# A change to a kernel

A Trainium2 kernel in Tile. Each change is traced through the code before it is run; then its result is given, and at the end why.

## The inputs

From the reference program:

~~~python
D_MODEL = 2048
BATCH = 1
SEQ = 256
DEPTH = 2
N_MEM = 256
N_MIXERS = 2
N_DIFF_LAYERS = (DEPTH + 1) // 2
N_MLA_LAYERS = DEPTH // 2
ROPE_THETA = 500000.0
Q_BLOCK = 128
EPS = 1e-6
DA_HEAD_DIM = 128
DA_HEADS = D_MODEL // (2 * DA_HEAD_DIM)
DA_ROT = DA_HEAD_DIM // 4
MLA_NOPE = 128
MLA_ROPE = 64
MLA_V = 128
MLA_HEADS = D_MODEL // MLA_V
MLA_Q_LORA = D_MODEL // 4
MLA_KV_LORA = D_MODEL // 4
CA_HEADS = 4
CA_HEAD_DIM = 128
D_FF = 4 * D_MODEL
kernel_name = "hybrid_diffattn_mla_memxattn_sqrelu"
_drawn_inputs = setup_inputs
def setup_inputs(seed: int = 0) -> dict:
    key = jax.random.key(seed)
    ks = jax.random.split(key, 22)
    D = D_MODEL
    return {
        "x": _normal(ks[0], (BATCH, SEQ, D), 1.0),
        "mem": _normal(ks[1], (BATCH, N_MEM, D), 1.0),
        "positions": jnp.broadcast_to(jnp.arange(SEQ, dtype=jnp.int32), (BATCH, SEQ)),
        "attn_norm": _gain(ks[2], (DEPTH, D)),
        "cross_norm": _gain(ks[3], (DEPTH, D)),
        "mlp_norm": _gain(ks[4], (DEPTH, D)),
        "mem_norm": _gain(ks[5], (D,)),
        "final_norm": _gain(ks[6], (D,)),
        "da_wqkv": _normal(ks[7], (N_DIFF_LAYERS, D, 3 * D), D ** -0.5),
        "da_lambda": _normal(ks[8], (N_DIFF_LAYERS, 4, DA_HEAD_DIM), 0.1),
        "da_subln": _gain(ks[9], (N_DIFF_LAYERS, 2 * DA_HEAD_DIM)),
        "da_wo": _normal(ks[10], (N_DIFF_LAYERS, D, D), D ** -0.5),
        "mla_wdown": _normal(ks[11], (N_MLA_LAYERS, D, MLA_Q_LORA + MLA_KV_LORA + MLA_ROPE), D ** -0.5),
        "mla_q_norm": _gain(ks[12], (N_MLA_LAYERS, MLA_Q_LORA)),
        "mla_kv_norm": _gain(ks[13], (N_MLA_LAYERS, MLA_KV_LORA)),
        "mla_wuq": _normal(ks[14], (N_MLA_LAYERS, MLA_Q_LORA, MLA_HEADS * (MLA_NOPE + MLA_ROPE)), MLA_Q_LORA ** -0.5),
        "mla_wukv": _normal(ks[15], (N_MLA_LAYERS, MLA_KV_LORA, MLA_HEADS * (MLA_NOPE + MLA_V)), MLA_KV_LORA ** -0.5),
        "mla_wo": _normal(ks[16], (N_MLA_LAYERS, MLA_HEADS * MLA_V, D), (MLA_HEADS * MLA_V) ** -0.5),
        "ca_wq": _normal(ks[17], (DEPTH, D, CA_HEADS * CA_HEAD_DIM), D ** -0.5),
        "ca_wkv": _normal(ks[18], (DEPTH, D, 2 * CA_HEADS * CA_HEAD_DIM), D ** -0.5),
        "ca_wo": _normal(ks[19], (DEPTH, CA_HEADS * CA_HEAD_DIM, D), (CA_HEADS * CA_HEAD_DIM) ** -0.5),
        "mlp_wup": _normal(ks[20], (DEPTH, D, D_FF), D ** -0.5),
        "mlp_wdown": _normal(ks[21], (DEPTH, D_FF, D), D_FF ** -0.5),
    }
def setup_inputs(seed=0):
    import zlib
    import numpy as np
    out = dict(_drawn_inputs(seed))
    spreads = {}
    factors = {'cross_norm': 8.0,
     'mlp_norm': 2.703,
     'mem_norm': 8.0,
     'final_norm': 2.789,
     'da_subln': 3.83,
     'mla_q_norm': 8.0,
     'mla_kv_norm': 8.0}
    for name, (base, spread) in spreads.items():
        noise = np.random.default_rng([zlib.crc32(name.encode()), seed]).standard_normal(out[name].shape)
        drawn = base * np.exp(spread * noise) if base else spread * noise
        out[name] = __import__('jax').numpy.asarray(drawn.astype(out[name].dtype))
    for name, factor in factors.items():
        out[name] = (out[name] * factor).astype(out[name].dtype)
    return out
~~~

## The kernel

This version passes the check below. Parts that the changes do not touch are left out, as marked.

~~~python
import math
from contextlib import ExitStack
import numpy as np
import concourse.bass as bass
import concourse.tile as tile
from concourse import mybir
from concourse._compat import with_exitstack
F32 = mybir.dt.float32
F32R = mybir.dt.float32r
I32 = mybir.dt.int32
AF = mybir.ActivationFunctionType
ALU = mybir.AluOpType
AX = mybir.AxisListType
P = 128
D = 2048
S = 256
NT = 2
# ... lines 18 to 23 stand in the diff
SC_MLA = 1.0 / math.sqrt(192)
SC_CA = 1.0 / math.sqrt(128)
DA_ROT, MLA_ROPE = 32, 64
NF = DA_ROT // 2 + MLA_ROPE // 2
G_ATTN, G_CROSS, G_MLP, G_MEM, G_Q, G_KV, G_SUB, NG = 0, 32, 64, 96, 112, 116, 120, 122
C_ID, C_MASK, C_FREQ, NC_ = 0, 128, 256, 256 + NF
@with_exitstack
def trunk(ctx, tc, x, xT, mem, memT, positions, gcols, gfinal, lam_vecs, consts, W, out):
    nc = tc.nc
    def pool(name, bufs, space=None):
# ... lines 34 to 40 stand in the diff
    small = pool("small", 6)
    ps_mm = pool("ps_mm", 4, bass.MemoryType.PSUM)
    ps_ax = pool("ps_ax", 4, bass.MemoryType.PSUM)
    serial = [0]
    def nm(s):
        serial[0] += 1
        return f"{s}_{serial[0]}"
    def unit():
        return units.tile([P, 2, 4, S], F32R, tag="unit", name=nm("unit"))
    def half_unit():
        return units.tile([P, 2, 2, S], F32R, tag="half", name=nm("half"), bufs=3)
# ... lines 52 to 57 stand in the diff
        tc.keep_in_program_order(nc.sync.dma_start(dst, src))
    stream = []
    def raw_tile():
        return wraw.tile([P, 4 * CH], F32, tag="raw", name=nm("raw"))
    def split_weights(src, width, pieces=2, loads=1):
        raw = raw_tile()
        n = 4 * width
        m = n // loads
        for i in range(loads):
            load(raw[:, i * m : (i + 1) * m], src[:, i * m : (i + 1) * m])
        m = n // pieces
        halves = []
        for i in range(pieces):
            at = i * m % (n // 2)
            if at == 0:
                halves.append([whalf.tile([P, 2 * CH], F32R, tag=tag, name=nm(tag)) for tag in ("whi", "wlo")])
# ... lines 74 to 79 left out
    ready = []
# ... lines 81 to 95 left out
    def matmul_chunk(acts, width=CH, turns=False):
        ps = [bank("mm") for _ in range(NT)]
        n = len(acts)
        def part(u, h, hi, lo, t):
            o = ps[t][:, :width]
            a = acts[u]
            for k in range(2):
                kk = 2 * h + k
                first = u == 0 and kk == 0
                last = u == n - 1 and kk == 3
                ah = a[:, 0, kk, t * P : (t + 1) * P]
# ... lines 107 to 133 stand in the diff
    maskr = keep.tile([P, P], F32R, name="maskr")
    mhalf = keep.tile([P, 1], F32, name="mhalf")
    nc.vector.memset(mhalf, -0.5)
    def split(dst, t, src):
        n = src.shape[1]
        hi = dst[:, 0, :n, t * P : (t + 1) * P]
        nc.scalar.copy(hi, src)
        nc.vector.tensor_tensor(dst[:, 1, :n, t * P : (t + 1) * P], src, f32(hi), ALU.subtract)
    def scaled(src, cols):
        tmp = work.tile([P, 4, P], F32, tag="xg", name=nm("xg"))
        nc.vector.tensor_tensor(tmp, src, cols.unsqueeze(2).broadcast_to([P, 4, P]), ALU.mult)
# ... lines 145 to 154 stand in the diff
            for i in (k, k + 1):
                raw, hi, gain = rows[:, i], dst[:, 0, i], g[:, gcol + 4 * u + i : gcol + 4 * u + i + 1]
                nc.scalar.activation(hi, raw, AF.Copy, scale=gain)
                nc.vector.scalar_tensor_tensor(dst[:, 1, i], raw, gain, f32(hi), ALU.mult, ALU.subtract)
        return dst
    def sum_squares(acc, src):
        junk = work.tile([P, CH], mybir.dt.bfloat16, tag="junk", name=nm("junk"), bufs=1)
        nc.scalar.activation(junk[:, : src.shape[1]], src, AF.Square, accum_out=acc)
    def rsqrt_mean(ss, n, count, extra=None):
        r = small.tile([P, 4], F32, tag="rs", name=nm("rs"))
        nc.vector.tensor_scalar(r[:, :n], ss, 1.0 / count, EPS, ALU.mult, ALU.add)
        nc.gpsimd.tensor_tensor(r[:, :n], r[:, :n], mhalf.broadcast_to([P, n]), ALU.pow)
        return r
    def row_norm(ss, count):
        tot = small.tile([P, 1], F32, tag="tot", name=nm("tot"))
        nc.vector.tensor_reduce(tot, ss, AX.X, ALU.add)
        return rsqrt_mean(tot, 1, count)
    def times(r, c, keep_name):
        o = small.tile([P, 1], F32, tag="times", name=nm(keep_name))
        nc.vector.tensor_scalar(o, r, c, None, ALU.mult)
        return o
    class Stream:
        def __init__(self, gcol):
            self.gcol = gcol
# ... lines 179 to 190 stand in the diff
    def add_residual(t, c, ps):
# ... lines 192 to 198 stand in the diff
        a, b = view[:, :, 0:half], view[:, :, half : 2 * half]
        c = cos.unsqueeze(1).broadcast_to([P, heads, half])
        s = sin.unsqueeze(1).broadcast_to([P, heads, half])
        m = [work.tile([P, heads, half], F32, tag=f"rope{i}", name=nm("rope"), padded_shape=[P, 4, 32], bufs=1) for i in range(2)]
        n = [work.tile([P, heads, half], F32, tag=f"rope{i + 2}", name=nm("rope"), padded_shape=[P, 4, 32], bufs=1) for i in range(2)]
        e = nc.gpsimd
        e.tensor_tensor(m[0], a, c, ALU.mult)
        e.tensor_tensor(m[1], b, s, ALU.mult)
        e.tensor_tensor(n[0], b, c, ALU.mult)
# ... lines 208 to 219 stand in the diff
        nc.scalar.activation(hi, ps, AF.Copy, scale=scale)
        nc.vector.scalar_tensor_tensor(lo, ps, scale, f32(hi), ALU.mult, ALU.subtract)
    def val(v, half, kb, lo, n):
        return v[:, half, 2 * kb : 2 * kb + 2, :].rearrange("p a b -> p (a b)")[:, lo : lo + n]
    def softmax(sb, n):
        w = CH // n
        nmax = small.tile([P, 4], F32, tag="nmax", name=nm("nmax"))
        ssum = small.tile([P, 4], F32, tag="ssum", name=nm("ssum"))
        pr = work.tile([P, CH], F32, tag="p", name=nm("p"), bufs=3)
        nc.vector.tensor_reduce(nmax[:, :n], sb.rearrange("p (n k) -> p n k", n=n), AX.X, ALU.max, negate=True)
        for i in range(n):
            nc.scalar.activation(
                pr[:, i * w : (i + 1) * w], sb[:, i * w : (i + 1) * w], AF.Exp,
                bias=nmax[:, i : i + 1], accum_out=ssum[:, i : i + 1],
            )
        rs = small.tile([P, 4], F32, tag="rsum", name=nm("rsum"))
        nc.vector.reciprocal(rs[:, :n], ssum[:, :n])
# ... lines 237 to 243 stand in the diff
        return o
    def scores(sb, blocks, nk, t, causal):
        m = len(blocks)
# ... lines 247 to 253 stand in the diff
                qs = slice(t * P, (t + 1) * P)
# ... lines 255 to 271 stand in the diff
                at = (2 * p - heads[0]) * nb
                src = pt[:, at : at + 2 * nb].rearrange("p (h b) q -> p h b q", b=nb)
# ... lines 274 to 335 stand in the diff
            r = rsqrt_mean(ss, 2, S)
            os = work.tile([P, CH], F32, tag="p", name=nm("os"), bufs=3)
            nc.vector.tensor_tensor(
# ... lines 339 to 345 stand in the diff
        plan.extend((name, 4 * c + g, CH) for c in range(4))
    plan_k("da_wqkv", 24)
    for gi in range(1, 4):
        plan_rows("da_wo", gi - 1)
        if gi < 3:
            plan_k("da_wqkv", 12, start=12 * (gi + 1))
    plan_k("ca_wkv0", 4)
    plan_rows("da_wo", 3)
    def plan_cross(l):
        plan_k(f"ca_wq{l}", 4)
# ... lines 356 to 366 stand in the diff
    plan_k("mla_wdown_end", 4, 320)
    def plan_mla(gi):
        plan.append(("mla_uq_rope", gi, 256))
        plan.append(("mla_uq", gi, CH))
        plan.append(("mla_ukv", 2 * gi, CH))
        plan.append(("mla_ukv", 2 * gi + 1, CH))
    plan_mla(0)
    plan_mla(1)
    for gi in range(1, 4):
        plan_rows("mla_wo", gi - 1)
        if gi < 3:
            plan_mla(gi + 1)
# ... lines 379 to 388 left out
    for _ in range(WARM):
        nc.tensor.matmul(idle, blank[:, :P], blank, start=True, stop=True)
    acts = []
# ... lines 392 to 398 left out
    cos = keep.tile([P, NT, NF], F32, name="cos")
    sin = keep.tile([P, NT, NF], F32, name="sin")
# ... lines 401 to 404 left out
    coef = keep.tile([P, 4], F32, name="coef")
# ... lines 406 to 414 left out
        norm.rstd = [row_norm(norm.ss[t], D)[:, 0:1] for t in range(NT)]
# ... lines 416 to 444 left out
    def mem_norm():
        for t in range(NT):
            ss = small.tile([P, 4], F32, tag="ss", name=nm("ss"))
            for c in range(4):
                mt = work.tile([P, CH], F32, tag="xg", name=nm("memrow"), padded_shape=[P, 4 * P])
                load(mt, mem[t * P : (t + 1) * P, c * CH : (c + 1) * CH])
                sum_squares(ss[:, c : c + 1], mt)
            r = row_norm(ss, D)
            k = keep.tile([P, 1], F32, name=nm("memr"))
            nc.vector.tensor_copy(k, r[:, 0:1])
            mem_rstd.append(k)
    def keep2(rs, scale, tag):
        o = []
        for t in range(NT):
            k = small.tile([P, 1], F32, tag=tag, name=nm(tag), bufs=4)
            nc.vector.tensor_scalar(k, rs[t], scale, None, ALU.mult)
# ... lines 461 to 467 stand in the diff
        return mk
    def mem_values(m):
        mv = unit()
        ps = matmul_chunk(m, turns=True)
        for t in range(NT):
            values(ps[t], t, mem_rstd[t], mv)
        return mv
    def project_out(acts_o, gcol):
        nxt = Stream(gcol)
# ... lines 477 to 482 left out
    def project_group(o, nxt=None, each=None):
        for c in range(4):
            ps = matmul_chunk([o])
            if each:
                each(c)
            for t in range(NT):
                add_residual(t, c, ps[t])
                if nxt:
                    nxt.feed(c, t, ps[t])
    def attention(project, attend, mid, gcol):
        held = project(0)
# ... lines 494 to 500 stand in the diff
            if gi < 3:
                held = project(gi + 1)
            mid(gi)
            last = o
        mk = mem_keys(m)
        nxt = Stream(gcol)
        project_group(last, nxt)
        return nxt, m, mk
# ... lines 509 to 520 stand in the diff
        rstd = keep2(norm.rstd, 1.0, "r1")
# ... lines 522 to 535 stand in the diff
                ps = matmul_chunk(hid[b], turns=nxt is not None and c == 3)
                for t in range(NT):
# ... lines 538 to 557 stand in the diff
                da_scales.append(keep2(norm.rstd, SC_DA, "rq"))
                da_scales.append(keep2(norm.rstd, 1.0, "r1"))
                tables()
            r = da_scales[i]
            for t in range(NT):
                heads_T(ps[t], t, r[t], dst, (cos[:, t, :hd], sin[:, t, :hd], 4, hd))
        ps = matmul_chunk(acts)
        for t in range(NT):
            values(ps[t], t, da_scales[1][t], v)
        return q, k, v
# ... lines 568 to 574 stand in the diff
    norm = mlp(0, norm, G_ATTN + 16)
# ... lines 576 to 645 stand in the diff
        return qr, q, k, v
    def attend_latent(held, o):
        qr, q, k, v = held
        attend4(
            lambda h, nk: [
# ... lines 651 to 657 stand in the diff
    down = mlp(1, norm, None)
    gf = f32(unit()).rearrange("p a b c -> p (a b c)")
    load(gf, gfinal)
    ss = [small.tile([P, 4], F32, tag="ss", name=nm("ss")) for _ in range(NT)]
    def finish(c, t, ps):
        cc = slice(c * CH, (c + 1) * CH)
        sum_squares(ss[t][:, c : c + 1], xs[t][:, cc])
        if c < 3:
            nc.gpsimd.tensor_tensor(xs[t][:, cc], xs[t][:, cc], gf[:, cc], ALU.mult)
            return
        r = row_norm(ss[t], D)
        for i in (3, 0, 1, 2):
            cc = slice(i * CH, (i + 1) * CH)
            y = xs[t][:, cc]
            if i == 3:
                nc.vector.scalar_tensor_tensor(y, y, r[:, 0:1], gf[:, cc], ALU.mult, ALU.mult)
            elif i == 2:
                nc.vector.tensor_scalar(y, y, r[:, 0:1], None, ALU.mult)
# ... lines 676 to 682 stand in the diff
    K, N = w.shape
    a = w.reshape(K // CH, 4, P, N // width, width)
# ... lines 685 to 691 stand in the diff
    x = f["x"][0]
    mem = f["mem"][0]
    a["x"] = np.ascontiguousarray(x)
    a["mem"] = np.ascontiguousarray(mem)
    a["xT"] = np.ascontiguousarray(x.T.reshape(16, P, S).transpose(1, 0, 2))
    a["memT"] = np.ascontiguousarray(mem.T.reshape(16, P, S).transpose(1, 0, 2))
    a["positions"] = np.ascontiguousarray(f["positions"][0].reshape(NT, P).T)
    gains = [f["attn_norm"], f["cross_norm"], f["mlp_norm"], f["mem_norm"], f["mla_q_norm"], f["mla_kv_norm"], f["da_subln"]]
    a["gcols"] = np.ascontiguousarray(np.concatenate([v.reshape(-1) for v in gains]).reshape(NG, P).T)
    a["gfinal"] = np.ascontiguousarray(np.broadcast_to(f["final_norm"][None, :], (P, D)))
    a["lam_vecs"] = np.ascontiguousarray(np.broadcast_to(f["da_lambda"][0][None], (P, 4, P)))
# ... lines 703 to 718 left out
    w["mla_uq"] = _pack(uq, (h[:, None] * 192 + d[None, :]).reshape(-1))
    w["mla_uq_rope"] = _pack(uq, (h[:, None] * 192 + 128 + d[None, :64]).reshape(-1), 256)
    kcols = (h[:, None] * 256 + d[None, :]).reshape(4, CH)
    w["mla_ukv"] = _pack(f["mla_wukv"][0], np.concatenate([np.concatenate([kcols[i], kcols[i] + P]) for i in range(4)]))
    w["mla_wo"] = _pack(f["mla_wo"][0])
    for l in range(2):
        w[f"ca_wq{l}"] = _pack(f["ca_wq"][l])
        w[f"ca_wkv{l}"] = _pack(f["ca_wkv"][l])
        w[f"ca_wo{l}"] = _pack(f["ca_wo"][l])
        w[f"mlp_wup{l}"] = _pack(f["mlp_wup"][l])
        w[f"mlp_wdown{l}"] = _pack_down(f["mlp_wdown"][l])
# ... lines 730 to 736 stand in the diff
        return nc.dram_tensor(f"in_{name}_dram", v.shape, mybir.dt.from_np(v.dtype), kind="ExternalInput").ap()
# ... lines 738 to 744 stand in the diff
    from concourse.bass_utils import run_bass_kernel_spmd
    nc, arrays = build(*_layout(inputs))
    r = run_bass_kernel_spmd(nc, [arrays], core_ids=[0])
    return r.results[0]["out_0_dram"].reshape(1, S, D)
~~~

## The check

Each version is built for the chip and then run in the instruction-level simulator with its race detector on. The run must end, and the outputs must be finite and agree with the reference within bounds. A version can fail by a data race, a semaphore race, a deadlock, NaN or inf, wrong values, a read of memory that it has not written, or a refusal by the build. The simulator fills memory that was never written with NaN and refuses most reads of bytes that still belong to an earlier tile. Tile gives a tile its slot at its first write; tiles of one tag take their slots in the order in which the code first writes them, while other ready work may be reordered; a deadlock over slots is found when the kernel is built.

## Change 1, to the kernel above

~~~diff
--- before.py
+++ after.py
@@ -18,6 +18,9 @@
 CH = 512
 EPS = 1e-6
 WARM = 16
+RAWS = 3
+MLP_BLOCKS = 4
+T_EV, T_TURN, T_ROT, T_SM, T_SQ, T_ADD, T_NORM = 2.6, 2.6, 9.0, 6.5, 4.4, 2.2, 4.5
 NEG = -1.0e30
 LAMBDA_INIT = 0.8 - 0.6 * math.exp(-0.3 * 0)
 SC_DA = 1.0 / math.sqrt(128)
@@ -34,7 +37,7 @@
         kw = {"space": space} if space else {}
         return ctx.enter_context(tc.tile_pool(name=name, bufs=bufs, **kw))
     keep = pool("keep", 1)
-    wraw = pool("wraw", 3)
+    wraw = pool("wraw", RAWS)
     whalf = pool("whalf", 4)
     units = pool("units", 10)
     work = pool("work", 2)
@@ -52,6 +55,74 @@
     def bank(tag="ax"):
         p = ps_mm if tag == "mm" else ps_ax
         return p.tile([P, CH], F32, tag=tag, name=nm(tag))
+    clock = [0.0]
+    side = []
+    free_banks = [4]
+    class Task:
+        def __init__(self, gen):
+            self.gen = gen
+            self.done = False
+            self.waits = None
+            self.ready = clock[0]
+            self.serial = serial[0]
+            side.append(self)
+            self.step()
+        def step(self):
+            try:
+                d = next(self.gen)
+            except StopIteration:
+                self.done = True
+                side.remove(self)
+                return
+            if isinstance(d, Task):
+                self.waits = d
+            else:
+                self.waits = None
+                self.ready = clock[0] + d
+        def due(self):
+            if self.waits is not None:
+                if not self.waits.done:
+                    return math.inf
+                self.waits = None
+                self.ready = clock[0]
+            return self.ready
+    def pump():
+        while True:
+            now = [t for t in side if t.due() <= clock[0]]
+            if not now:
+                return
+            min(now, key=lambda t: (t.ready, t.serial)).step()
+    def need(tasks):
+        for task in tasks:
+            while not task.done:
+                nxt = min(side, key=lambda t: (t.due(), t.serial))
+                clock[0] = max(clock[0], nxt.due())
+                nxt.step()
+    class Held:
+        def __init__(self, tile):
+            self.tile = tile
+            self.tasks = []
+        def run(self, gen):
+            self.tasks.append(Task(gen))
+            return self
+        def __getitem__(self, i):
+            return self.tile[i]
+    def side_bank():
+        while not free_banks[0]:
+            yield 0.5
+        free_banks[0] -= 1
+        return bank()
+    def give_back():
+        free_banks[0] += 1
+    def mmul(o, stationary, moving, start, stop):
+        n = 1
+        for d in moving.shape[1:]:
+            n *= d
+        clock[0] += max(0.11, n / 2400 + 0.0133)
+        return nc.tensor.matmul(o, stationary, moving, start=start, stop=stop)
+    def flip(o, src):
+        clock[0] += 0.109
+        nc.tensor.transpose(o, src, ident)
     def f32(ap):
         return ap.bitcast(F32)
     def load(dst, src):
@@ -107,27 +178,33 @@
                 al = a[:, 1, kk, t * P : (t + 1) * P]
                 wh = hi[:, k * width : (k + 1) * width]
                 wl = lo[:, k * width : (k + 1) * width]
-                nc.tensor.matmul(o, ah, wh, start=first, stop=False)
-                nc.tensor.matmul(o, ah, wl, start=False, stop=False)
-                nc.tensor.matmul(o, al, wh, start=False, stop=last)
+                mmul(o, ah, wh, first, False)
+                mmul(o, ah, wl, False, False)
+                mmul(o, al, wh, False, last)
+            pump()
+        def ready_unit(u):
+            need(acts[u].tasks)
         for u in range(n - 2 if turns else n):
             for h, (hi, lo) in enumerate(take()):
+                ready_unit(u)
                 for t in range(NT):
                     part(u, h, hi, lo, t)
         if turns:
             parts = [(u, h, *w) for u in (n - 2, n - 1) for h, w in enumerate(take())]
+            for u in (n - 2, n - 1):
+                ready_unit(u)
             for t in range(NT):
                 for p in parts:
                     part(*p, t)
         return ps
     def mm3(o, sh, sl, mh, ml, start, stop):
-        nc.tensor.matmul(o, sh, mh, start=start, stop=False)
-        nc.tensor.matmul(o, sh, ml, start=False, stop=False)
-        nc.tensor.matmul(o, sl, mh, start=False, stop=stop)
+        mmul(o, sh, mh, start, False)
+        mmul(o, sh, ml, False, False)
+        mmul(o, sl, mh, False, stop)
     const = keep.tile([P, NC_], F32, name="const")
     g = keep.tile([P, NG], F32, name="g")
     pos = keep.tile([P, NT], I32, name="pos")
-    lamv = work.tile([P, 4, P], F32, tag="ev", name="lamv", bufs=3)
+    lamv = work.tile([P, 4, P], F32, tag="ev", name="lamv", bufs=6)
     xs = [keep.tile([P, D], F32, name=f"x{t}") for t in range(NT)]
     ident = const[:, C_ID : C_ID + P]
     identr = keep.tile([P, P], F32R, name="identr")
@@ -145,10 +222,10 @@
         return tmp
     def transpose4(src, pt):
         for k in range(4):
-            nc.tensor.transpose(pt[:, k * P : (k + 1) * P], src[:, k * P : (k + 1) * P], ident)
+            flip(pt[:, k * P : (k + 1) * P], src[:, k * P : (k + 1) * P])
         return pt.rearrange("p (k t) -> p k t", k=4)
     def given_unit(src, u, gcol):
-        dst = unit()
+        dst = Held(unit())
         rows = raw_tile().rearrange("p (k t) -> p k t", t=S)
         for k in (0, 2):
             load(rows[:, k : k + 2], src[:, 4 * u + k : 4 * u + k + 2, :])
@@ -179,12 +256,16 @@
             self.units = {}
             self.ss = [small.tile([P, 4], F32, tag="ss", name=nm("ss")) for _ in range(NT)]
         def feed(self, c, t, ps):
+            if c not in self.units:
+                self.units[c] = Held(unit())
             xc = xs[t][:, c * CH : (c + 1) * CH]
-            if c not in self.units:
-                self.units[c] = unit()
-            pt = transpose4(xc, ps)
-            split(self.units[c], t, scaled(pt, g[:, self.gcol + 4 * c : self.gcol + 4 * c + 4]))
-            sum_squares(self.ss[t][:, c : c + 1], xc)
+            def task():
+                sum_squares(self.ss[t][:, c : c + 1], xc)
+                yield T_ADD
+                pt = transpose4(xc, ps)
+                split(self.units[c], t, scaled(pt, g[:, self.gcol + 4 * c : self.gcol + 4 * c + 4]))
+                yield T_TURN
+            self.units[c].run(task())
         def done(self):
             self.rstd = [row_norm(self.ss[t], D)[:, 0:1] for t in range(NT)]
             return [self.units[c] for c in range(4)]
@@ -192,7 +273,7 @@
         xc = xs[t][:, c * CH : (c + 1) * CH]
         nc.vector.tensor_tensor(xc, xc, ps, ALU.add)
     def evacuate(ps, scale):
-        e = work.tile([P, CH], F32, tag="ev", name=nm("ev"), bufs=3)
+        e = work.tile([P, CH], F32, tag="ev", name=nm("ev"), bufs=6)
         nc.scalar.activation(e[:, : ps.shape[1]], ps, AF.Copy, scale=scale)
         return e
     def rope(view, cos, sin, heads, half):
@@ -208,12 +289,21 @@
         e.tensor_tensor(n[1], a, s, ALU.mult)
         e.tensor_tensor(a, m[0], m[1], ALU.subtract)
         e.tensor_tensor(b, n[0], n[1], ALU.add)
-    def heads_T(ps, t, scale, dst, rot=None):
-        e = evacuate(ps, scale)
-        if rot:
-            cos, sin, heads, half = rot
-            rope(e.rearrange("p (h d) -> p h d", h=heads), cos, sin, heads, half)
-        split(dst, t, transpose4(e, ps))
+    def heads_T(ps, t, scale, dst, rot=None, spare=False):
+        def task():
+            e = evacuate(ps, scale)
+            if rot:
+                cos, sin, heads, half = rot
+                rope(e.rearrange("p (h d) -> p h d", h=heads), cos, sin, heads, half)
+            yield T_ROT if rot else T_EV
+            b = ps
+            if spare:
+                b = yield from side_bank()
+            split(dst, t, transpose4(e, b))
+            if spare:
+                give_back()
+            yield T_TURN
+        dst.run(task())
     def values(ps, t, scale, dst):
         hi = dst[:, 0, 2 * t : 2 * t + 2, :].rearrange("p a b -> p (a b)")
         lo = dst[:, 1, 2 * t : 2 * t + 2, :].rearrange("p a b -> p (a b)")
@@ -237,7 +327,7 @@
         return pr, rs
     def prob_T(src, n, pt):
         for i in range(n):
-            nc.tensor.transpose(pt[:, i * P : (i + 1) * P], src[:, i * P : (i + 1) * P], ident)
+            flip(pt[:, i * P : (i + 1) * P], src[:, i * P : (i + 1) * P])
         o = work.tile([P, 2, CH], F32R, tag="pT", name=nm("pT"), padded_shape=[P, 2, 4 * S])
         nc.scalar.copy(o[:, 0, : n * P], pt[:, : n * P])
         nc.vector.tensor_tensor(o[:, 1, : n * P], pt[:, : n * P], f32(o[:, 0, : n * P]), ALU.subtract)
@@ -247,7 +337,7 @@
         view = sb[:, : m * nk].rearrange("p (m k) -> p m k", m=m)
         masked = causal and nk == P
         if masked:
-            nc.tensor.matmul(view, identr, maskr.unsqueeze(1).broadcast_to([P, m, P]), start=True, stop=False)
+            mmul(view, identr, maskr.unsqueeze(1).broadcast_to([P, m, P]), True, False)
         for b, pairs in enumerate(blocks):
             n = len(pairs)
             for i, (q, qi, mh, ml) in enumerate(pairs):
@@ -255,17 +345,18 @@
                 end = b == m - 1 if masked else not causal
                 mm3(view[:, b], q[:, 0, qi, qs], q[:, 1, qi, qs], mh, ml, i == 0 and not masked, i == n - 1 and end)
             if causal and not masked:
-                nc.tensor.matmul(view[:, b, t * P :], identr, maskr, start=False, stop=True)
-    def attend4(score_pairs, v, dst, causal):
+                mmul(view[:, b, t * P :], identr, maskr, False, True)
+    def attend4(score_pairs, inputs, v, dst, causal):
         pTs = [work.tile([P, 2, 2, 2, S], F32R, tag="pT", name=nm("pT")) for _ in range(2)]
         def probs(t, heads, nk):
-            sb = bank()
+            sb = yield from side_bank()
             scores(sb, [score_pairs(h, nk) for h in heads], nk, t, causal)
             pr, rs = softmax(sb, len(heads))
             nc.vector.tensor_tensor(
                 pr.rearrange("p (h k) -> p h k", k=nk), pr.rearrange("p (h k) -> p h k", k=nk),
                 rs[:, : len(heads)].unsqueeze(2).broadcast_to([P, len(heads), nk]), ALU.mult,
             )
+            yield T_SM
             pt = transpose4(pr, sb)
             nb = nk // P
             for p in range(heads[0] // 2, heads[-1] // 2 + 1):
@@ -274,62 +365,95 @@
                 hi = pTs[p][:, 0, :, :nb, t * P : (t + 1) * P]
                 nc.scalar.copy(hi, src)
                 nc.vector.tensor_tensor(pTs[p][:, 1, :, :nb, t * P : (t + 1) * P], src, f32(hi), ALU.subtract)
-        if causal:
-            probs(0, range(4), P)
-        for p in range(2):
-            for t in range(1 if causal else 0, NT):
-                probs(t, range(2 * p, 2 * p + 2), S)
-        if callable(v):
-            v = v()
-        pos_ = [bank() for _ in range(2)]
-        def weighted(p, i, kb):
+            give_back()
+            yield T_TURN
+        def weighted(po, p, i, kb, passes, first, last):
+            vt = v() if callable(v) else v
             q = slice(kb * P if causal else 0, S)
-            o = pos_[p][:, i * S : (i + 1) * S][:, q]
-            col = (2 * p + i) * P
-            mm3(
-                o, val(v, 0, kb, col, P), val(v, 1, kb, col, P),
-                pTs[p][:, 0, i, kb, q], pTs[p][:, 1, i, kb, q],
-                kb == 0 and (causal or i == 0), kb == 1 and (causal or i == 1),
-            )
-        if not causal:
-            for h in range(4):
-                weighted(h // 2, h % 2, 0)
-        for p in range(2):
-            po = pos_[p]
-            for i in range(2):
-                for kb in (0, 1) if causal else (1,):
-                    weighted(p, i, kb)
+            o = po[:, i * S : (i + 1) * S][:, q]
+            for j, (sv, sp) in enumerate(passes):
+                mmul(
+                    o, val(vt, sv, kb, (2 * p + i) * P, P), pTs[p][:, sp, i, kb, q],
+                    first and j == 0, last and j == len(passes) - 1,
+                )
+        def result(p, po):
             hi = dst[:, 0, 2 * p : 2 * p + 2, :]
             src = po.rearrange("p (h q) -> p h q", h=2)
             nc.scalar.copy(hi, src)
             nc.vector.tensor_tensor(dst[:, 1, 2 * p : 2 * p + 2, :], src, f32(hi), ALU.subtract)
+        PASSES = ((0, 0), (0, 1), (1, 0))
+        def task():
+            for i in inputs:
+                yield i
+            blocks = []
+            if causal:
+                blocks.append(Task(probs(0, range(4), P)))
+                yield 2.7
+            for p in range(2):
+                for t in range(1 if causal else 0, NT):
+                    blocks.append(Task(probs(t, range(2 * p, 2 * p + 2), S)))
+                    yield 1.3
+            for b in blocks:
+                yield b
+            if causal:
+                for p in range(2):
+                    po = yield from side_bank()
+                    for i in range(2):
+                        for kb in range(2):
+                            weighted(po, p, i, kb, PASSES, kb == 0, kb == 1)
+                    result(p, po)
+                    give_back()
+                    yield 1.3
+            else:
+                pos_ = []
+                for p in range(2):
+                    pos_.append((yield from side_bank()))
+                while not v():
+                    yield 0.5
+                for kb, passes in ((0, PASSES), (1, PASSES[:2]), (1, PASSES[2:])):
+                    for p in range(2):
+                        for i in range(2):
+                            weighted(pos_[p], p, i, kb, passes, kb == 0 and i == 0, passes == PASSES[2:] and i == 1)
+                for p in range(2):
+                    result(p, pos_[p])
+                    give_back()
+            yield T_TURN
+        dst.run(task())
     def attend_diff(q, k, v, dst, coef, subcols):
-        for t in range(NT):
-            po = bank()
+        def block(t, heads, out):
             nk = (t + 1) * P
-            for heads in ([(0, 1)] if t == 0 else [(0,), (1,)]):
-                sb = bank()
-                comps = [s for h in heads for s in (2 * h, 2 * h + 1)]
-                scores(sb, [[(q, s, k[:, 0, s, :nk], k[:, 1, s, :nk])] for s in comps], nk, t, True)
-                n = 2 * len(heads)
-                pr, rs = softmax(sb, n)
-                nc.vector.tensor_tensor(rs[:, :n], rs[:, :n], coef[:, :n], ALU.mult)
-                a = work.tile([P, S], F32, tag="a", name=nm("a"))
-                for i in range(len(heads)):
-                    p0 = pr[:, 2 * i * nk : (2 * i + 1) * nk]
-                    p1 = pr[:, (2 * i + 1) * nk : (2 * i + 2) * nk]
-                    ai = a[:, i * nk : (i + 1) * nk]
-                    nc.vector.tensor_scalar(ai, p1, rs[:, 2 * i + 1 : 2 * i + 2], None, ALU.mult)
-                    nc.vector.scalar_tensor_tensor(ai, p0, rs[:, 2 * i : 2 * i + 1], ai, ALU.mult, ALU.add)
-                pT = prob_T(a, 2, sb)
-                nb = nk // P
-                for i, h in enumerate(heads):
-                    for kb in range(nb):
-                        blk = slice((i * nb + kb) * P, (i * nb + kb + 1) * P)
-                        mm3(
-                            po[:, h * S : (h + 1) * S], pT[:, 0, blk], pT[:, 1, blk],
-                            val(v, 0, kb, h * S, S), val(v, 1, kb, h * S, S), kb == 0, kb == nb - 1,
-                        )
+            sb = yield from side_bank()
+            comps = [s for h in heads for s in (2 * h, 2 * h + 1)]
+            scores(sb, [[(q, s, k[:, 0, s, :nk], k[:, 1, s, :nk])] for s in comps], nk, t, True)
+            n = 2 * len(heads)
+            pr, rs = softmax(sb, n)
+            nc.vector.tensor_tensor(rs[:, :n], rs[:, :n], coef[:, :n], ALU.mult)
+            a = work.tile([P, S], F32, tag="a", name=nm("a"))
+            for i in range(len(heads)):
+                p0 = pr[:, 2 * i * nk : (2 * i + 1) * nk]
+                p1 = pr[:, (2 * i + 1) * nk : (2 * i + 2) * nk]
+                ai = a[:, i * nk : (i + 1) * nk]
+                nc.vector.tensor_scalar(ai, p1, rs[:, 2 * i + 1 : 2 * i + 2], None, ALU.mult)
+                nc.vector.scalar_tensor_tensor(ai, p0, rs[:, 2 * i : 2 * i + 1], ai, ALU.mult, ALU.add)
+            yield T_SM + 1
+            pT = prob_T(a, 2, sb)
+            give_back()
+            yield T_TURN
+            if not out:
+                out.append((yield from side_bank()))
+            po = out[0]
+            nb = nk // P
+            for i, h in enumerate(heads):
+                for kb in range(nb):
+                    blk = slice((i * nb + kb) * P, (i * nb + kb + 1) * P)
+                    mm3(
+                        po[:, h * S : (h + 1) * S], pT[:, 0, blk], pT[:, 1, blk],
+                        val(v, 0, kb, h * S, S), val(v, 1, kb, h * S, S), kb == 0, kb == nb - 1,
+                    )
+        def normed(t, blocks, out):
+            for b in blocks:
+                yield b
+            po = out[0]
             ss = small.tile([P, 2], F32, tag="ss2", name=nm("ss2"))
             for h in range(2):
                 sum_squares(ss[:, h : h + 1], po[:, h * S : (h + 1) * S])
@@ -339,7 +463,23 @@
                 os.rearrange("p (h d) -> p h d", h=2), po.rearrange("p (h d) -> p h d", h=2),
                 r[:, 0:2].unsqueeze(2).broadcast_to([P, 2, S]), ALU.mult,
             )
+            yield T_NORM
             split(dst, t, scaled(transpose4(os, po), subcols))
+            give_back()
+            yield T_TURN
+        def task():
+            for i in q.tasks + k.tasks:
+                yield i
+            out = [[], []]
+            b0 = Task(block(0, (0, 1), out[0]))
+            yield 4.0
+            b1 = Task(block(1, (0,), out[1]))
+            n0 = Task(normed(0, [b0], out[0]))
+            yield 4.0
+            b2 = Task(block(1, (1,), out[1]))
+            yield Task(normed(1, [b1, b2], out[1]))
+            yield n0
+        dst.run(task())
     def plan_k(name, n, width=CH, start=0):
         plan.extend((name, start + i, width) for i in range(n))
     def plan_rows(name, g):
@@ -356,11 +496,9 @@
         plan_k(f"ca_wkv{l}", 4, start=4)
         plan_k(f"ca_wo{l}", 4)
     def plan_mlp(l):
-        for b in range(9):
-            if b < 8:
-                plan_k(f"mlp_wup{l}", 8, start=8 * b)
-            if b >= 1:
-                plan_k(f"mlp_wdown{l}", 8, start=8 * (b - 1))
+        for b in range(MLP_BLOCKS):
+            plan_k(f"mlp_wup{l}", 16, start=16 * b)
+            plan_k(f"mlp_wdown{l}", 16, start=16 * b)
     plan_cross(0)
     plan_mlp(0)
     plan_k("mla_wdown", 8, 3 * P)
@@ -461,7 +599,7 @@
             o.append(k)
         return o
     def mem_keys(m):
-        mk = unit()
+        mk = Held(unit())
         ps = matmul_chunk(m)
         for t in range(NT):
             heads_T(ps[t], t, mem_rstd[t], mk)
@@ -494,7 +632,7 @@
         last = None
         m = []
         for gi in range(4):
-            o = unit()
+            o = Held(unit())
             attend(held, o)
             if last is not None:
                 project_group(last, each=(lambda c: m.append(given_unit(memT, c, G_MEM))) if gi == 3 else None)
@@ -509,12 +647,17 @@
     def cross(l, norm, m, mk):
         a = norm.done()
         rq = keep2(norm.rstd, SC_CA, "rq")
-        q = unit()
+        q = Held(unit())
         ps = matmul_chunk(a)
         for t in range(NT):
             heads_T(ps[t], t, rq[t], q)
-        o = unit()
-        attend4(lambda h, nk: [(q, h, mk[:, 0, h, :], mk[:, 1, h, :])], lambda: mem_values(m), o, False)
+        o = Held(unit())
+        mv = []
+        attend4(
+            lambda h, nk: [(q, h, mk[:, 0, h, :], mk[:, 1, h, :])], q.tasks + mk.tasks,
+            lambda: mv[0] if mv else None, o, False,
+        )
+        mv.append(mem_values(m))
         return project_out([o], G_MLP + 16 * l)
     def mlp(l, norm, gnext):
         a = norm.done()
@@ -522,14 +665,18 @@
         hid = {}
         def up(b):
             hid[b] = []
-            for c in range(2):
-                dst = unit()
+            for c in range(4):
+                dst = Held(unit())
                 ps = matmul_chunk(a)
+                def task(t, ps, dst):
+                    r = work.tile([P, CH], F32, tag="ev", name=nm("ev"), bufs=6)
+                    nc.scalar.activation(r, ps, AF.Relu, scale=rstd[t])
+                    nc.gpsimd.tensor_tensor(r, r, r, ALU.mult)
+                    yield T_SQ
+                    split(dst, t, transpose4(r, ps))
+                    yield T_TURN
                 for t in range(NT):
-                    r = work.tile([P, CH], F32, tag="ev", name=nm("ev"), bufs=3)
-                    nc.scalar.activation(r, ps[t], AF.Relu, scale=rstd[t])
-                    nc.gpsimd.tensor_tensor(r, r, r, ALU.mult)
-                    split(dst, t, transpose4(r, ps[t]))
+                    dst.run(task(t, ps[t], dst))
                 hid[b].append(dst)
         def down(b, nxt=None):
             for c in range(4):
@@ -538,20 +685,20 @@
                     add_residual(t, c, ps[t])
                     if nxt is not None:
                         nxt(c, t, ps[t])
-        up(0)
-        for b in range(1, 8):
+        for b in range(MLP_BLOCKS):
             up(b)
-            down(b - 1)
+            if b < MLP_BLOCKS - 1:
+                down(b)
         if gnext is None:
             return down
         nxt = Stream(gnext)
-        down(7, nxt.feed)
+        down(b, nxt.feed)
         return nxt
     da_scales = []
     hooks[2] = first_norm
     hd = DA_ROT // 2
     def project_diff(gi):
-        q, k, v = unit(), unit(), unit()
+        q, k, v = Held(unit()), Held(unit()), unit()
         for i, dst in enumerate((q, k)):
             ps = matmul_chunk(acts)
             if not da_scales:
@@ -568,7 +715,7 @@
     norm, m, mk = attention(
         project_diff,
         lambda h, o: attend_diff(*h, o, coef, gsub),
-        lambda gi: mem_norm() if gi == 2 else None,
+        lambda gi: mem_norm() if gi == 1 else None,
         G_CROSS,
     )
     norm = cross(0, norm, m, mk)
@@ -576,70 +723,87 @@
     acts = norm.done()
     rk = keep2(norm.rstd, 1.0, "r1")
     hm = MLA_ROPE // 2
-    krope = half_unit()
+    krope = Held(half_unit())
     LAT = 3 * P
     def latent_piece(es, at, ps, lo, n):
         for t in range(NT):
             nc.scalar.activation(es[t][:, at : at + n], ps[t][:, lo : lo + n], AF.Copy, scale=rk[t])
-    def latent(es, banks, gcol):
-        dst = unit()
+    def latent(es, gcol):
+        dst = Held(unit())
         rs = []
+        def task(t):
+            yield T_EV
+            b = yield from side_bank()
+            split(dst, t, scaled(transpose4(es[t], b), g[:, gcol : gcol + 4]))
+            give_back()
+            yield T_TURN
         for t in range(NT):
             ss = small.tile([P, 1], F32, tag="ssl", name=nm("ssl"))
             sum_squares(ss, es[t])
             rs.append(rsqrt_mean(ss, 1, CH)[:, 0:1])
-            split(dst, t, scaled(transpose4(es[t], banks[t]), g[:, gcol : gcol + 4]))
+            dst.run(task(t))
         return dst, rs
     def latent_rows():
-        return [work.tile([P, CH], F32, tag=tag, name=nm("lat"), bufs=3) for tag in ("ev", "p")]
+        return [work.tile([P, CH], F32, tag="ev", name=nm("lat"), bufs=6) for _ in range(NT)]
     eq, ekv = latent_rows(), latent_rows()
     ps = matmul_chunk(acts, LAT)
     latent_piece(eq, 0, ps, 0, LAT)
     ps = matmul_chunk(acts, LAT)
     latent_piece(eq, LAT, ps, 0, CH - LAT)
     latent_piece(ekv, 0, ps, CH - LAT, 2 * LAT - CH)
-    cq, rs = latent(eq, ps, G_Q)
+    cq, rs = latent(eq, G_Q)
     rq = keep2(rs, SC_MLA, "rq")
     ps = matmul_chunk(acts, 320)
     latent_piece(ekv, 2 * LAT - CH, ps, 0, 2 * P)
-    kr_banks = [bank() for _ in range(NT)]
     ropes = []
     for t in range(NT):
         e = work.tile([P, 4, P], F32, tag="xg", name=nm("kr"))
         nc.vector.memset(e, 0.0)
         nc.scalar.activation(e[:, 0, 0:64], ps[t][:, 2 * P : 2 * P + 64], AF.Copy, scale=rk[t])
         ropes.append(e)
-    ckv, rs = latent(ekv, ps, G_KV)
+    ckv, rs = latent(ekv, G_KV)
     rkv = keep2(rs, 1.0, "rkv")
     def shared_key():
         for t in range(NT):
             e = ropes[t]
             rope(e[:, 0:1, 0:64], cos[:, t, hd:], sin[:, t, hd:], 1, hm)
             nc.vector.tensor_copy(e[:, 1, 64:128], e[:, 0, 0:64])
-            pt = kr_banks[t]
+        yield T_ROT
+        b = yield from side_bank()
+        for t in range(NT):
+            pt = b[:, 2 * t * P : 2 * (t + 1) * P]
             for i in range(2):
-                nc.tensor.transpose(pt[:, i * P : (i + 1) * P], e[:, i, :], ident)
-            split(krope, t, pt[:, : 2 * P].rearrange("p (k t) -> p k t", k=2))
+                flip(pt[:, i * P : (i + 1) * P], ropes[t][:, i, :])
+            split(krope, t, pt.rearrange("p (k t) -> p k t", k=2))
+        give_back()
+        yield T_TURN
     def project_latent(gi):
-        qr, q, k, v = half_unit(), unit(), unit(), unit()
-        pr = matmul_chunk([cq], 256)
-        turned = []
-        for t in range(NT):
-            e = evacuate(pr[t][:, :256], rq[t])
-            rope(e[:, :256].rearrange("p (h d) -> p h d", h=4), cos[:, t, hd:], sin[:, t, hd:], 4, hm)
-            turned.append(e)
+        qr, q, k, v = Held(half_unit()), Held(unit()), Held(unit()), unit()
+        ps = matmul_chunk([cq], 256)
+        def rotated(ps):
+            es = []
+            for t in range(NT):
+                e = evacuate(ps[t][:, :256], rq[t])
+                rope(e[:, :256].rearrange("p (h d) -> p h d", h=4), cos[:, t, hd:], sin[:, t, hd:], 4, hm)
+                es.append(e)
+            yield T_ROT
+            b = yield from side_bank()
+            for t in range(NT):
+                pt = b[:, 2 * t * P : 2 * (t + 1) * P]
+                for i in range(2):
+                    flip(pt[:, i * P : (i + 1) * P], es[t][:, i * P : (i + 1) * P])
+                split(qr, t, pt.rearrange("p (k t) -> p k t", k=2))
+            give_back()
+            yield T_TURN
+        qr.run(rotated(ps))
         ps = matmul_chunk([cq])
-        for t in range(NT):
-            heads_T(ps[t], t, rq[t], q)
+        if gi == 0:
+            krope.run(shared_key())
+        for t in range(NT):
+            heads_T(ps[t], t, rq[t], q, spare=True)
         ps = matmul_chunk([ckv])
         for t in range(NT):
-            for i in range(2):
-                nc.tensor.transpose(pr[t][:, i * P : (i + 1) * P], turned[t][:, i * P : (i + 1) * P], ident)
-            split(qr, t, pr[t][:, : 2 * P].rearrange("p (k t) -> p k t", k=2))
-        if gi == 0:
-            shared_key()
-        for t in range(NT):
-            heads_T(ps[t], t, rkv[t], k)
+            heads_T(ps[t], t, rkv[t], k, spare=True)
         ps = matmul_chunk([ckv])
         for t in range(NT):
             values(ps[t], t, rkv[t], v)
@@ -651,7 +815,7 @@
                 (q, h, k[:, 0, h, :nk], k[:, 1, h, :nk]),
                 (qr, h // 2, krope[:, 0, h % 2, :nk], krope[:, 1, h % 2, :nk]),
             ],
-            v, o, True,
+            qr.tasks + q.tasks + k.tasks + krope.tasks, v, o, True,
         )
     norm, m, mk = attention(project_latent, attend_latent, lambda gi: None, G_CROSS + 16)
     norm = cross(1, norm, m, mk)
@@ -676,7 +840,7 @@
             else:
                 nc.scalar.activation(y, y, AF.Copy, scale=r[:, 0:1])
             nc.sync.dma_start(out[t * P : (t + 1) * P, cc], y)
-    down(7, finish)
+    down(MLP_BLOCKS - 1, finish)
 def _pack(w, cols=None, width=CH):
     if cols is not None:
         w = w[:, cols]
@@ -685,7 +849,7 @@
     a = a.transpose(3, 0, 2, 1, 4)
     return np.ascontiguousarray(a).reshape(-1, P, 4 * width)
 def _pack_down(w):
-    return np.concatenate([_pack(w[b * 1024 : (b + 1) * 1024]) for b in range(8)])
+    return np.concatenate([_pack(b) for b in np.split(w, MLP_BLOCKS)])
 def _layout(i):
     f = {k: np.asarray(v) for k, v in i.items()}
     a = {}
@@ -730,7 +894,7 @@
     return a, w
 def build(a, w):
     import concourse.bacc as bacc
-    nc = bacc.Bacc("TRN2", target_bir_lowering=False, num_devices=1)
+    nc = bacc.Bacc("TRN2", target_bir_lowering=False, num_devices=1, dynamic_dma_scratch_size=1024)
     arrays = {}
     def dram(name, v):
         arrays[f"in_{name}_dram"] = v
@@ -738,7 +902,7 @@
     args = [dram(k, a[k]) for k in ("x", "xT", "mem", "memT", "positions", "gcols", "gfinal", "lam_vecs", "consts")]
     weights = {k: dram(k, v) for k, v in w.items()}
     o = nc.dram_tensor("out_0_dram", (S, D), F32, kind="ExternalOutput").ap()
-    with tile.TileContext(nc, schedule_with_timeline_sim=True) as tc:
+    with tile.TileContext(nc, schedule_with_timeline_sim=True) as tc, tc.manual_schedule(engines={mybir.EngineType.PE}):
         trunk(tc, *args, weights, o)
     return nc, arrays
 def kernel(**inputs):
~~~

### Trace

1. Hunks in order.
 - Constants; `wraw` depth named, still 3.
 - `Task`, `pump`, `need`, `Held`, `side_bank` (counter of 4 over tag "ax"), and `mmul`/`flip`, which advance a modelled `clock`.
 - `matmul_chunk`: calls `need` before reading a unit and `pump` after each part. Tag "ev" goes from 3 to 6 slots.
 - `given_unit`, `Stream.feed`, `heads_T`: `Held` units, with transposes deferred into tasks.
 - `attend4`, `attend_diff`: generator tasks over "ax" banks and tags "p", "a", "pT".
 - MLP: 4 blocks of 4 units; plan and `_pack_down` follow.
 - `mem_norm` moves to gi 1.
 - MLA: `latent`, `shared_key`, `project_latent` deferred; latent rows all take "ev"; `kr_banks` removed.
 - `build`: DMA scratch 1024, and `tc.manual_schedule(engines={mybir.EngineType.PE})`.

2. MLP indices. `plan_k(f"mlp_wup{l}", 16, start=16 * b)` matches 4 output chunks times 4 K pieces. `np.split(w, 4)` gives 2048-row blocks, each packed as 4 outputs times 4 K pieces, so `start=16 * b` is right again. The order up(b), down(b) equals the plan. Live units are `a` 4 + hid 4 = 8 of 10. Nothing is wrong here.

3. Can a deferred task still hold a "mm" bank when the chunk two later needs it? A 1-unit chunk is 24 matmuls at 512/2400 + 0.0133 = 0.227, so 5.4 on the clock. `feed` waits 2.2 and mem-key `heads_T` 2.6, both traced inside the next chunk. `T_ROT` 9.0 on "mm" banks occurs only in the diff projection, where a 4-unit chunk is 21.8. In the latent projection `spare=True` moves the transposes to side banks. The four "mm" slots suffice.

4. Accumulation in `weighted`. Causal: start on kb 0 and pass 0, each i finished before the next. Non-causal: start only at kb 0, i 0, and i = 1 lands on cleared bits, which the Trainium skill's PSUM page says overwrites. The three passes are hi·hi, hi·lo, lo·hi, as `mm3` had. Values are unchanged.

5. `attend_diff`: `if not out` could in principle be passed by both b1 and b2 while a bank is awaited. Both then use `out[0]`, so at worst a bank count is lost. At the modelled times (b1 about 4 ahead of b2, at most three banks taken) it does not arise.

6. Tag "p" has 3 slots while cross attention starts four `probs`. The fourth `Exp` waits for the first `pr`. On PE the four score groups do not read `pr`, and the first transposes need only the first `pr`. No cycle.

7. The last hunk fixes PE to the order in which the code emits its instructions; the other compute engines stay reorderable. Every slot wait must therefore be checked for this pattern: a PE instruction waits on a slot that only a later PE instruction releases. Tags "ev", "pT", "unit" and "half" were tried with the clock: the releasing matmuls or transposes are emitted first. Tag "xg" remains.

8. Tag "xg" lives in `work = pool("work", 2)`. Neither `scaled` nor the "kr" tiles pass `bufs`, so there are two slots. Among its users in the MLA prologue, by first write:
 - cq's `scaled` tiles, from `latent(eq, G_Q)`. The tasks are due at 2.6, and the following `matmul_chunk(acts, 320)` lasts 96 × 0.147 = 14, so both are emitted inside that chunk.
 - `ropes`: `nc.vector.memset(e, 0.0)` for t = 0 and 1. These take both slots.
 - ckv's `scaled` tiles, from `latent(ekv, G_KV)`, called after the ropes loop. Each first write is the `tensor_tensor` into `tmp`.

9. What releases the two rope tiles? Their last readers are `flip(pt[:, i * P : (i + 1) * P], ropes[t][:, i, :])` in `shared_key`, on PE. That generator is started by `krope.run(shared_key())` under `if gi == 0`, after the q chunk. It does its gpsimd/vector work, then `yield T_ROT`, which is 9.0.

10. Where do those flips land in PE order? Let the qr chunk start at clock 0. It is 24 × 0.12 = 2.9. The ckv tasks fall due about 2.6 and emit their transposes and `split(dst, t, scaled(...))`. The q chunk ends near 9 with those flips counted; call this c1. `shared_key` becomes due at c1 + 9. The next PE work is `matmul_chunk([ckv])` for k. Its `ready_unit(0)` finds the ckv tasks done, or drains their last `T_TURN`, so its first matmul is emitted at about c1. The k chunk takes 5.4 plus a few flips. The rope flips therefore come in the v chunk, after the first k matmul.

11. Could `need` pull the flips earlier? It runs the earliest-due task only until the listed tasks are done. The ckv tasks do not wait on krope, and their due times precede c1 + 9. No line makes `ckv` depend on `krope`, so nothing closes this.

12. The cycle: the first k matmul reads `ckv`. `ckv` is written by `split` from `tmp`. `tmp` needs an "xg" slot. Both slots belong to the ropes until the flips. The flips stand behind that k matmul in fixed PE order. Reordering on ACT, DVE or gpsimd cannot break it, as the ropes were first written earlier under the same tag.

13. Why did the earlier version escape? There too the k chunk was written before `shared_key()`, but PE was not under the manual schedule. The shared-key transposes needed only ropes and `kr_banks`, so they could be issued before the k matmuls. The change removes that freedom and keeps both rope tiles in the two-slot tag.

14. Remaining: space. "ev" grows by 3 × 2 KiB = 6 KiB. The SBUF page puts the descriptor carveout at 16 KiB per partition, and the scratch argument is cut to 1024 bytes, which leaves room if that argument governs the carveout. Moving `mem_norm` earlier still precedes `mem_keys`. Neither fails ahead of the cycle.

15. Forecast: the slot cycle over "xg" between the rope tiles and ckv's `scaled` tiles is independent of timing once the PE order is emitted, and slot deadlocks are found at build. Expected failure: deadlock.

Verdict before the run: it deadlocks (chance of passing: 6 in 100).

### Result

The version deadlocked.

~~~text
DeadlockException: Deadlock detected!
Tile xg_1756_9833 (needed by I-9834, InstTensorTensor from kernel.py::221) is waiting for a slot of tag 'xg' of pool 'work' (bufs=2); all of that tag's slots are held by kr_1733_9765, kr_1734_9768.
Tile whi_1772_9874 (needed by I-9876, InstTensorCopy from kernel.py::147) is waiting for a slot of tag 'whi' of pool 'whalf' (bufs=4); all of that tag's slots are held by whi_1729_9731, whi_1731_9735, whi_1751_9796, whi_1753_9800.
Tile raw_1817_10067 (needed by I-10068, InstDMACopy from kernel.py::129) is waiting for a slot of tag 'raw' of pool 'wraw' (bufs=3); all of that tag's slots are held by raw_1771_9872, raw_1788_9934, raw_1800_9997.
If the tiles on a line above must be live at the same time, raise bufs= for their tag or give some of them another tag.
  line 910, in kernel: nc, arrays = build(*_layout(inputs))
  line 905, in build: with tile.TileContext(nc, schedule_with_timeline_sim=True) as tc, tc.manual_schedule(engines={mybir.EngineType.PE}):
~~~

## Trying a fix

Step 12 found this fault. Message line 1 is its cycle: `kr_1733` and `kr_1734` hold both "xg" slots that `xg_1756`, a ckv `scaled` tile, needs. The `whi` and `raw` lines are weight prefetch queued behind stalled PE. Rope tiles can leave "xg"; "ev" has six slots.

~~~diff
--- before.py
+++ after.py
@@ -758,5 +758,5 @@
     ropes = []
     for t in range(NT):
-        e = work.tile([P, 4, P], F32, tag="xg", name=nm("kr"))
+        e = work.tile([P, 4, P], F32, tag="ev", name=nm("kr"), bufs=6)
         nc.vector.memset(e, 0.0)
         nc.scalar.activation(e[:, 0, 0:64], ps[t][:, 2 * P : 2 * P + 64], AF.Copy, scale=rk[t])
~~~

The ckv `scaled` tiles reuse "xg" slots freed by cq without any later PE work. In "ev", eq, ekv and ropes fill six; the rotated rows take eq's slots, q takes ekv's, and k takes those freed by flips due near 12, before the k chunk ends near 15. Space is unchanged. The main risk is a later PE-order cycle or race that the build has not reached. Chance of passing: 74 in 100.

The patched version passed the check.

The pass confirms that moving the ropes out of "xg" removes the slot deadlock; the patched version was not run on a chip. It cures the fault and adds no order by hand. It gives up two of six "ev" slots until the rope flips, so other uses of "ev" may overlap less. The prefetch reading of the "whi" and "raw" lines guessed at left-out lines. The forecast's "near 15" recounts to about 16.

## Why change 1 failed

The rule comes from the check's own statement and the message: tiles of one tag are first written in code order, and each needs a slot. With TensorE fixed to emission order, the TensorE instruction that frees a slot must not stand behind one that depends on a tile waiting for that slot, or on a tile of the tag queued after it.

In the kernel before the change the tag and the late flips stood too. What protected them was that TensorE was not fixed in order, so the flips could go before the k matmuls.

On a chip. The build stops while the instructions are being ordered, so no program exists and nothing reaches a chip.

The trace in hindsight. Steps 8 to 12 decided it, and the message confirms the slot holders by name.

The counts recompute: 24 × 0.12 = 2.9, 24 × 0.227 = 5.4, 96 × 0.147 = 14, and flips due at about 18 against a k chunk ending near 16 (about 9.2, plus 5.4 of matmuls, plus 12 flips of 0.109).

Step 5 leaned on unworked times ("at most three banks taken"), and step 14 guessed what the scratch argument governs. The patched version passed without changing either place, so the check objects to neither. The trace did not foresee the "whi" and "raw" lines.

To carry over. When a change fixes one engine's order, list for each slot tag whose slots can all be taken its holders and the instruction on that engine that frees them. Then check that no earlier instruction of the engine depends on the tile that waits for that slot, or on a tile of the tag first written after it. A tile that finds another slot of the tag free, once the tiles of the tag before it in code order are first written, does not wait for a slot.
